# A change to a kernel

A Trainium2 kernel in Tile. Each change is traced through the code before it is run; then its result is given, and at the end why.

## The inputs

From the reference program:

~~~python
D_MODEL = 1024
BATCH = 1
SEQ = 1024
DEPTH = 1
GRID_W = 64
HEAD_DIM = 64
D_MIX = D_MODEL
C_WIDTH = D_MIX // 4
A_WIDTH = ((D_MIX - C_WIDTH) // 2 // HEAD_DIM) * HEAD_DIM
B_WIDTH = D_MIX - C_WIDTH - A_WIDTH
A_HEADS = A_WIDTH // HEAD_DIM
B_HEADS = B_WIDTH // HEAD_DIM
NA_KH = 8
NA_KW = 16
POOL_WINDOWS = (2, 4, 8, 16)
N_POOL_GROUPS = 4
POOL_CH = C_WIDTH // N_POOL_GROUPS
R_W = 32
R_A = 32
R_G = 64
DECAY_SCALE = math.exp(-0.5)
GN_EPS = 64e-5
IN_WIDTH = 3 * A_WIDTH + 3 * B_WIDTH + R_W + R_A + R_G + C_WIDTH
N_GROUPS = 4
EXPERTS_PER_GROUP = 8
N_EXPERTS = N_GROUPS * EXPERTS_PER_GROUP
TOP_K = 2
D_EXPERT = 512
MOE_BLOCK = 128
ALPHA = (2 * DEPTH) ** 0.25
BETA = (8 * DEPTH) ** -0.25
LN_EPS = 1e-5
NEG_INF = -1e30
kernel_name = "hybrid_natten_rwkv7_pool_hmoe_encoder"
~~~

The reference program's inputs, by name, type and shape:

~~~text
x: float32 [1, 1024, 1024]
c: float32 [1, 1024]
w_mod: float32 [1, 1024, 6144]
b_mod: float32 [1, 6144]
w_in: float32 [1, 1024, 2688]
na_rpb: float32 [1, 6, 15, 31]
rw_conv: float32 [1, 3, 1152]
rw_w0: float32 [1, 2, 384]
rw_w_up: float32 [1, 2, 32, 384]
rw_a0: float32 [1, 2, 384]
rw_a_up: float32 [1, 2, 32, 384]
rw_g_up: float32 [1, 64, 384]
rw_k_k: float32 [1, 384]
rw_k_a: float32 [1, 384]
rw_r_k: float32 [1, 6, 64]
rw_gn_gain: float32 [1, 384]
rw_gn_bias: float32 [1, 384]
pool_w: float32 [1, 4, 64, 64]
pool_scale: float32 [1, 256]
w_out: float32 [1, 1024, 1024]
ln1_gain: float32 [1, 1024]
ln1_bias: float32 [1, 1024]
ln2_gain: float32 [1, 1024]
ln2_bias: float32 [1, 1024]
moe_w_group: float32 [1, 1024, 4]
moe_b_group: float32 [1, 4]
moe_w_expert: float32 [1, 1024, 32]
moe_b_expert: float32 [1, 32]
moe_w_gate: float32 [1, 32, 1024, 512]
moe_w_up: float32 [1, 32, 1024, 512]
moe_w_down: float32 [1, 32, 512, 1024]
~~~

## The kernel

This version passes the check below. Parts that the changes do not touch are left out, as marked.

~~~python
import itertools
import math
from contextlib import ExitStack, nullcontext
import numpy as np
import concourse.bass as bass
import concourse.tile as tile
from concourse import mybir
F32 = mybir.dt.float32
F32R = mybir.dt.float32r
I32 = mybir.dt.int32
AF = mybir.ActivationFunctionType
OP = mybir.AluOpType
AX = mybir.AxisListType
PSUM = bass.MemoryType.PSUM
DRAM = bass.MemoryType.DRAM
D = 1024
S = 1024
# ... lines 18 to 24 left out
NB, NPRE, NX, NY, NP = 3, 3, 2, 2, 50
# ... lines 26 to 28 left out
def _consts():
# ... lines 30 to 91 left out
    add("ecol", np.stack([p, 4 * p, np.where(p < NPRE, p, 0), p >= NPRE, p == 0], axis=1))
    add("m3", np.broadcast_to((128 * np.arange(8)[:, None] + np.array([0, 32, 64])).reshape(1, 24), (128, 24)))
    add("before", np.broadcast_to(2 * np.arange(1, 16) + (3 - NPRE), (128, 15)))
# ... lines 95 to 107 left out
class Builder:
# ... lines 109 to 152 left out
    def load_w(self, wp, c0, to=None):
# ... lines 154 to 157 left out
        hi, lo = ((to or wp).tile([128, D], F32, name=n, bufs=3).bitcast(F32R).rearrange("p (k n) -> p k n", k=8)
# ... lines 159 to 180 left out
    def phase1(self):
# ... lines 182 to 185 left out
        self.wd = dt("wd", 2, 3, 128, 2, 1040)
# ... lines 187 to 189 left out
        with ExitStack() as ctx:
# ... lines 191 to 197 left out
            with pool("xs", 2, side="right") as xs:
# ... lines 199 to 209 left out
                for tt in range(8):
                    xt = (xs.tile([128, D], F32, name="xt", bufs=XTB) if tt < XTB else
                          wp.tile([128, D], F32, name=("w_h", "w_l")[tt % 2]))
# ... lines 213 to 343 left out
    def norm_rows(self, pool, src, sums, junk, dst, gain, bias, alone, out_sum):
        nc, n = self.nc, -1.0 / D
# ... lines 346 to 351 left out
        nc.scalar.activation(mv[:, 2:3], mv[:, 1:2], AF.Sqrt, bias=self.eps[:, 0:1], scale=1.0 / D)
# ... lines 353 to 382 left out
    def pool_branch(self, st, ps, g, h):
# ... lines 384 to 388 left out
        W = S + 16
        a = st.tile([128, W], F32, name="pa", bufs=1)
        b = st.tile([128, W], F32, name="pb", bufs=1)
        nc.vector.tensor_add(a[:, 1:W], h[:, 0:W - 1], h[:, 1:W])
        cur, other, lo, hi = a, b, 1, W
# ... lines 394 to 408 left out
        y = st.tile([128, W], F32, name="pa", bufs=1)[:, 0:S]
# ... lines 410 to 451 left out
    def lora(self, ps, lb):
        nc, C = self.nc, self.C
        for d in range(2):
# ... lines 455 to 462 left out
            for ct in range(3):
# ... lines 464 to 479 left out
                nc.sync.dma_start(self.wd[d, ct], wf)
# ... lines 481 to 490 left out
    def natten(self, hp, at, ps):
# ... lines 492 to 494 left out
        for h in range(2):
            src = bass.AP(tensor=self.rpbd.tensor, offset=self.rpbd.offset + (2 * hp + h) * 15 * 8192 + 63,
# ... lines 497 to 568 left out
    def rwkv_prep(self, hp, pp, ps, exact):
# ... lines 570 to 618 left out
        for d in range(2):
            incl = slice(1, 65) if d == 0 else slice(0, 64)
            excl = slice(0, 64) if d == 0 else slice(1, 65)
            for nh in range(2):
                ns = slice(512 * nh, 512 * nh + 512)
                wa = pp.tile([128, 2, 8, 65], F32, name="wa", bufs=2)
                nc.sync.dma_start(wa.rearrange("p a c j -> p a (c j)"), self.wd[d, hp][:, :, 520 * nh:520 * nh + 520])
# ... lines 626 to 684 left out
    def rwkv_solve(self, am, rp, first=False):
# ... lines 686 to 701 left out
        T = rp.tile([128, 32, 32], F32, name="T")
# ... lines 703 to 717 left out
    def rwkv_inverse(self, am, t, rp, tp, ps):
# ... lines 719 to 737 left out
        for g in range(4):
            lo, y1 = self.lo, self.y1
# ... lines 740 to 747 left out
            for h in range(2):
                for b in range(2):
                    nc.scalar.activation(y1[Q(h, b), :, Q(h, 1 - b)], py[Q(h, b), :, 0:32], AF.Copy, scale=-1.0)
            px = ps.tile([128, 4, 64], F32, name="g")
            for j in range(4):
                c = 4 * g + j
                nc.tensor.matmul(px[:, j], y1[:, j], te[:, c:c + 2].rearrange("p c s -> p (c s)"), start=True, stop=True)
# ... lines 755 to 758 left out
    def rwkv_scan(self, hp, am, tt, rp, ps, after, yp=None):
# ... lines 760 to 782 left out
        def direction(d):
            B, K = slice(64 * d, 64 * d + 64), slice(64 - 64 * d, 128 - 64 * d)
            at = lambda step: divmod(step if d == 0 else 15 - step, 4)
            def start(step):
                g, j = at(step)
# ... lines 788 to 790 left out
                for h in range(2):
                    nc.tensor.matmul(p[B, 0, H[h]], am[:, j, h, B], sv[:, j, H[h]], start=h == 0, stop=step == 0,
                                     skip_group_check=True)
                return p
            def output(step, p, S0):
                g, j = at(step)
# ... lines 797 to 814 left out
            for step in range(16):
                g, j = at(step)
                zr, sv, bt = group(d, g)
                if j == (2 if d == 0 else 1) and step < 12:
# ... lines 819 to 825 left out
                if S0 is not None and step < 15:
# ... lines 827 to 837 left out
                last = step, p, S0
                if step == 15:
# ... lines 840 to 842 left out
                pn = start(step + 1)
                yield
                sn = self.sn[d][step % 2]
# ... lines 846 to 852 left out
                yield "step"
            output(*last)
        def run():
# ... lines 856 to 858 left out
            while live:
                ends = 0
                for it in list(live):
# ... lines 862 to 865 left out
                    ends += got == "step"
# ... lines 867 to 904 left out
    def phase3_weights(self, p3, wp, mk):
        nc, I = self.nc, self.I
        self.wo = []
        for k in range(8):
            w = mk.tile([128, D], F32, name=("m_l", "m_h")[k % 2])
            r = 128 * (0, 1, 2, 3, 4, 6, 7, 5)[k]
            nc.sync.dma_start(w, I["w_out"][0, r:r + 128, :])
            self.wo.append(self.split(wp, w, [128, D], f"wo{k}", 1, (nc.gpsimd, nc.vector)[WOE[k]]))
        self.rows = p3.tile([128, 3, D], F32, name="rows")
        nc.sync.dma_start(self.rows[:, 2], self.rows_d[2])
        for i, nm in enumerate(("ln1_gain", "ln1_bias")):
            nc.sync.dma_start(self.rows[:, i], I[nm][0:1, :].to_broadcast([128, D]))
# ... lines 917 to 922 left out
    def phase3(self, p3, wo, mk, ps):
        nc, tc, I, C = self.nc, self.tc, self.I, self.C
        rows = self.rows
        with ExitStack() as ctx:
# ... lines 927 to 935 left out
            row1 = wk.tile([128, D], F32, name="row1", bufs=1)
            g1 = wk.tile([128, D], F32, name="g1", bufs=1)
            def load(tt):
                ts = slice(128 * tt, 128 * tt + 128)
                m = mk.tile([128, 7, 128], F32, name="m", bufs=MB)
                got = nc.sync.dma_start(m, self.mixd[:, :, ts].rearrange("k p t -> p k t")).ins
                t = wk.tile([128, D], F32, name="t", bufs=4)
                nc.sync.dma_start(t, I["x"][0, ts, :])
                if tt == 0:
                    nc.sync.dma_start(g1, self.rows_d[0])
                    nc.sync.dma_start(row1, self.rows_d[1])
                return m, t, got
            loaded = [load(tt) for tt in range(LA)]
            alone = lambda tt: tt >= ALONE
            def project(tt):
                if tt + LA < 8:
                    loaded.append(load(tt + LA))
                m, t, got = loaded[tt]
                mh, ml = (mk.tile([128, D], F32, name=n).bitcast(F32R).rearrange("p (k t) -> p k t", k=8)
# ... lines 955 to 976 left out
            def norms(tt, x1, sm, cum):
                ts = slice(128 * tt, 128 * tt + 128)
                u = wk.tile([128, D], F32, name="u", bufs=3)
# ... lines 980 to 1013 left out
    def route_tile(self, tt, pl, cum, wk, ps):
# ... lines 1015 to 1065 left out
        if cum is not None:
            new = tile(32, "cum")
            V.tensor_add(new, cum, A)
            return new
        return A
    def router(self, tc):
        nc, I = self.nc, self.I
        self.rtc = tc
        with ExitStack() as ctx:
            p = ctx.enter_context(tc.tile_pool(name="rt", bufs=1))
            ps = ctx.enter_context(tc.tile_pool(name="psr", bufs=2, space=PSUM))
            self.expert_load(2, (self.wg[2], self.wu[2], self.wd[2]), range(3))
            self.route(p, ps)
    def route(self, p, ps):
# ... lines 1080 to 1091 left out
        low = p.tile([1, NPRE], I32, name="low")
        for x in range(NPRE):
# ... lines 1094 to 1106 left out
        V.scalar_tensor_tensor(nB, C["kbase"], NPRE - 0.5, nB, op0=OP.is_gt, op1=OP.mult)
# ... lines 1108 to 1110 left out
        V.tensor_scalar(tot[:, 1:2], tot[:, 1:2], float(NPRE - 1), None, op0=OP.add)
# ... lines 1112 to 1116 left out
        V.tensor_scalar(col(5), col(3), 2.0, float(3 - NPRE) + 4096.0, op0=OP.mult, op1=OP.add)
# ... lines 1118 to 1142 left out
        V.tensor_scalar(w[E, 0:15], C["before"][E], col(1), None, op0=OP.is_le)
# ... lines 1144 to 1147 left out
        V.scalar_tensor_tensor(col(2), col(1), float(NPRE), col(2), op0=OP.add, op1=OP.add)
# ... lines 1149 to 1181 left out
        w3, ty, ex = T(24), T(8), T(8)
        V.tensor_scalar(w3[E], C["m3"][E], cnt[E, 32:33], None, op0=OP.is_lt)
        V.tensor_reduce(ty[E], w3[E].rearrange("p (a b) -> p a b", b=3), axis=AX.X, op=OP.add)
        V.tensor_scalar(ex[E], ty[E], 1.0, None, op0=OP.min)
        V.scalar_tensor_tensor(ty[E], ex[E], ec(1), ty[E], op0=OP.mult, op1=OP.add)
# ... lines 1187 to 1195 left out
        V.tensor_tensor(cl[:, 0:NPRE], cl[:, 0:NPRE], low, op=OP.max)
# ... lines 1197 to 1199 left out
        new = p.tile([1, NP], I32, name="new")
        V.tensor_tensor(new[:, 0:NP - NB], ce[:, NB:NP], ce[:, 0:NP - NB], op=OP.not_equal)
        V.tensor_tensor(cl[:, NB:NP], cl[:, NB:NP], new[:, 0:NP - NB], op=OP.mult)
# ... lines 1203 to 1222 left out
    def mixer(self, ctx, tc):
# ... lines 1224 to 1229 left out
        with pool("ps2", space=PSUM) as ps0:
            with ExitStack() as left:
# ... lines 1232 to 1234 left out
                with pool("ri", side="right") as ri, pool("at", side="right") as at:
                    self.lo = ri.tile([128, 4, 128], F32, name="lo")
                    self.y1 = ri.tile([128, 4, 128], F32, name="y1")
                    self.sn = [[rp.tile([128, 128], F32, name=f"sn{d}{i}") for i in range(2)] for d in range(2)]
                    for t in [self.lo, self.y1] + self.sn[0] + self.sn[1]:
# ... lines 1240 to 1262 left out
    def plan(self, am, ri, rp, ps, bank, fill):
# ... lines 1264 to 1277 left out
        for hp in range(3):
            y, scan = then
            for i, _ in enumerate(scan):
                if hp and i == OUT:
                    self.rwkv_out(*old, rp, ps, ri)
# ... lines 1283 to 1298 left out
            if hp < 2:
                old = hp, y
# ... lines 1301 to 1303 left out
    def experts(self):
# ... lines 1305 to 1308 left out
        wg, wu, wd = self.wg, self.wu, self.wd
        idx, code, ident, xg = self.idx, self.code, self.C["ident"], self.xg
        y = sb("m_y", [128, NY, D])
        o = _CONST_COLS["bdones"][0]
        assert _CONST_COLS["iota128"][0] - o >= D + 160
        g2, ls = self.cst[:, o:o + D], self.cst[:, o + D:o + D + 160].rearrange("p (t n) -> p t n", t=8)
# ... lines 1315 to 1318 left out
        of = [w[:, i] for w in (wd[0], wd[1]) for i in range(4)]
# ... lines 1320 to 1324 left out
        junk = wd[2][:, 0]
# ... lines 1326 to 1328 left out
        py = [pt(f"m_py{i}") for i in range(2)]
        sems = {}
        names = ["T0", "T1", "xh", "xl", "hH", "lH", "hD", "lD", "fH", "fD", "hl", "fin", "sil", "h", "ht", "hs", "y0", "y1", "e0", "e1", "late", "g2", "o"]
        names += [f"l{i}" for i in range(8)] + ["x1a", "x1b", "tail_pe", "tail_act", "tail_dve"]
        names += [f"{w}{b}" for w in "GUD" for b in range(NB)]
# ... lines 1334 to 1336 left out
        sem = sems.__getitem__
        W = [I["moe_w_gate"][0], I["moe_w_up"][0], I["moe_w_down"][0]]
# ... lines 1339 to 1354 left out
        def go_on(e, g, new, end, step):
            if g + 1 < SURE:
                step(g + 1)
            elif g + 1 == NP:
                end()
            else:
                with e.If(new == 0):
                    end()
                with e.If(new > 0):
                    step(g + 1)
        def pipeline(e, rows, head, down, turn):
            def step(g, old, c):
                new = size(e, g + 1) if g + 1 < NP else None
                by_size(e, c, lambda t: head(g, t))
                if new is not None:
                    by_size(e, new, lambda t: rows(g + 1, t))
                if g and down:
                    by_size(e, old, lambda t: down(g - 1, t))
                if turn:
                    by_size(e, c, lambda t: turn(g, t))
                go_on(e, g, new, lambda: down and by_size(e, c, lambda t: down(g, t)), lambda k: step(k, c, new))
            c = size(e, 0)
            by_size(e, c, lambda t: rows(0, t))
            step(0, None, c)
        def wait(e, name, v):
            if v > 0:
                e.wait_ge(sem(name), v)
        def part(g, H, k):
            b, r = g % NB, (k if H else 8 + k) % RING
            return (wgu[b][:, :, k] if H else wd[b][:, k].rearrange("p (i n) -> p i n", i=2)), rh[:, r], rl[:, r]
        def free(e, g, H, k, end):
            if H and k >= RING:
                wait(e, "fH", 8 * g + k - RING + 1)
            elif H:
                wait(e, "fH", 8 * g - 1 + min(k, 1))
                if k < 2:
                    wait(e, "fD", 3 * (g - 2) + k + 2)
                else:
                    wait(e, "y1", g - 1)
            elif k == 3:
                wait(e, "fD", 3 * g + 1)
            else:
                wait(e, "fH", 8 * g + 8 if end else 8 * g + 14 + k)
                if end:
                    wait(e, "y1", g)
        def slices(e, g, c, which, end=False):
            if which is None:
                return
            with e.If(c == 3):
                for H, k in which:
                    w, hi, lo = part(g, H, k)
                    n = 8 * g + k + 1 if H else 4 * g + k + 1
                    x = "H" if H else "D"
                    if e is self.act:
                        if k == 0:
                            for y in "GU" if H else "D":
                                e.wait_ge(sem(f"{y}{g % NB}"), 16 * (g // NB + 1))
                        free(e, g, H, k, end)
                        e.copy(hi, w).then_inc(sem("h" + x), 1)
                    else:
                        e.wait_ge(sem("h" + x), n)
                        e.tensor_sub(lo, w, hi.bitcast(F32)).then_inc(sem("l" + x), 1)
        def split_pipeline(e, rows, head, out, turn):
            H = lambda *ks: [(1, k) for k in ks]
            Dn = lambda *ks: [(0, k) for k in ks]
            def step(g, old, c):
                new = size(e, g + 1) if g + 1 < NP else None
                slices(e, g, c, H(3, 4, 5, 6, 7))
                if g:
                    slices(e, g - 1, old, Dn(0, 1, 2))
                by_size(e, c, lambda t: head(g, t))
                if new is not None:
                    by_size(e, new, lambda t: rows(g + 1, t))
                if g:
                    slices(e, g - 1, old, Dn(3))
                if new is not None:
                    slices(e, g + 1, new, H(0, 1))
                if g and out:
                    by_size(e, old, lambda t: out(g - 1, t))
                if new is not None:
                    slices(e, g + 1, new, H(2))
                turn(g, c)
                def end():
                    slices(e, g, c, Dn(0, 1, 2, 3), True)
                    if out:
                        by_size(e, c, lambda t: out(g, t))
                go_on(e, g, new, end, lambda k: step(k, c, new))
            c = size(e, 0)
            by_size(e, c, lambda t: rows(0, t))
            slices(e, 0, c, H(0, 1, 2))
            step(0, None, c)
        tail = self.tail_plan(sem, yall, x1a, of, ls, gain, bias, [(pgu[0], pgu[1]), tuple(pT), tuple(py)], junk)
        with nc.Block() as blk:
            @blk.sync
            def _(e):
                sent = []
                def load(dst, src, name, n, on=None):
                    if len(sent) >= 2:
                        e.wait_ge(*sent[-2])
                    e.dma_start(dst, src, cond=on).then_inc(sem(name), 16)
                    sent.append((sem(name), 16 * n))
                def finish(g):
                    for x in sent[-3:]:
                        e.wait_ge(*x)
                    wait(e, "T1", g + 1)
                    for i, n in enumerate(("ln2_gain", "ln2_bias")):
                        e.dma_start(self.late[:, i], I[n][0:1, :].to_broadcast([128, D])).then_inc(sem("late"), 16)
                    wait(e, "fH", 8 * (g - (g - 2) % NB + 1))
                    for i, w in enumerate((wg[2], wu[2])):
                        e.dma_start(w.rearrange("p (t k) n -> p t (k n)", k=2),
                                    self.x1d[512 * i:512 * i + 512, :].rearrange("(t p) d -> p t d", p=128)
                                    ).then_inc(sem("x1" + "ab"[i]), 16)
                    for k in range(g - NY + 1, g + 1):
                        wait(e, f"sc{k % NY}", 16 * (k // NY + 1))
# ... lines 1469 to 1494 stand in the diff
                e.wait_ge(sem("o"), 128)
            @blk.gpsimd
            def _(e):
                off = lambda a: bass.IndirectOffsetOnAxis(ap=a, axis=0)
                c = []
                def gather(g, c):
                    by_size(e, c, lambda t: e.indirect_dma_start(
                        out=xg[0:t, g % NX], out_offset=None, in_=self.u2d, in_offset=off(idx[0:t, g:g + 1]),
                        bounds_check=S - 1, oob_is_err=False).then_inc(sem(f"xg{g % NX}"), 16))
                def rows_out(g, c):
                    def send(t):
                        e.wait_ge(sem("e0"), g + 1)
                        e.wait_ge(sem("e1"), g + 1)
                        e.indirect_dma_start(
                            out=self.ys_d, out_offset=off(idx[0:t, NP + g:NP + g + 1]), in_=y[0:t, g % NY], in_offset=None,
                            bounds_check=2 * S + NPRE - 1, oob_is_err=False).then_inc(sem(f"sc{g % NY}"), 16)
                    by_size(e, c, send)
                def landed(g):
                    wait(e, f"sc{g % NY}", 16 * (g // NY + 1))
                def refill(g, c):
                    wait(e, "T1", g - NX + 1)
                    gather(g, c)
                def step(g, c):
                    k = g + 1 + NX
                    if k < NP:
                        c = c + [size(e, k)]
                        if_any(e, c[-1], k, lambda: refill(k, c[-1]))
                    rows_out(g, c[0])
                    go_on(e, g, c[1] if g + 1 < NP else None, lambda: [landed(k) for k in range(g - NY + 1, g + 1)],
                          lambda k: step(k, c[1:]))
                for g in range(NX + 1):
                    c.append(size(e, g))
                    refill(g, c[g])
                step(0, c)
            @blk.tensor
            def _(e):
                mm = e.matmul
                def rows(g, t):
                    e.wait_ge(sem(f"xg{g % NX}"), 16 * (g // NX + 1))
                    for hf in range(2):
                        for j in range(4):
                            k = 4 * hf + j
                            i = e.transpose(pT[hf][:, t * j:t * j + t], xg[0:t, g % NX, k:D:8], ident[0:t, 0:t])
                        i.then_inc(sem(f"T{hf}"), 1)
                def parts(b, t):
                    return (((0, wu[b], 0), (64, wg[b], 0)) if t == 64 else
                            ((0, wu[b], 0), (32, wu[b], 256), (64, wg[b], 0), (96, wg[b], 256)))
                def passes(g, H, k, out, hi, lo, first, last, done):
                    _, wh, wl = part(g, H, k)
                    n, x = (8 * g + k + 1, "H") if H else (4 * g + k + 1, "D")
                    e.wait_ge(sem("h" + x), n)
                    for l in (hi, lo):
                        for i in range(2):
                            mm(out[i], l, wh[:, i], start=first and l is hi, stop=False)
                    e.wait_ge(sem("l" + x), n)
                    for i in range(2):
                        done(i, mm(out[i], hi, wl[:, i], start=False, stop=last))
                def head(g, t):
                    b, n = g % NB, g // NB + 1
                    e.wait_ge(sem("xh"), 2 * g + 2)
                    e.wait_ge(sem("xl"), 2 * g + 2)
                    if t == 128:
                        for k in range(8):
                            passes(g, 1, k, pgu, xTr[:, k], xTl[:, k], k == 0, k == 7,
                                   lambda i, m: m.then_inc(sem("fH"), 1) if i else None)
                    else:
                        e.wait_ge(sem(f"G{b}"), 16 * n)
                        e.wait_ge(sem(f"U{b}"), 16 * n)
                        n = 8 * t
                        for k in range(8):
                            for o, w, c in parts(b, t):
                                i = mm(pgu[0][o:o + t, 0:n], xT[:, k, 0:t], w[:, k, c:c + n], start=k == 0, stop=k == 7)
                        i.then_inc(sem("fH"), 8)
                def turn(g, t):
                    e.wait_ge(sem("h"), 2 * g + 2)
                    n, r = (512, 128) if t == 128 else (8 * t, 64)
                    for j in range(n // 128):
                        i = e.transpose(ph[:, r * j:r * j + r], h[0:r, 128 * j:128 * j + 128], ident[0:r, 0:r])
                    i.then_inc(sem("ht"), 1)
                def down(g, t):
                    b = g % NB
                    e.wait_ge(sem("hs"), g + 1)
                    wait(e, "e0", g)
                    wait(e, "e1", g)
# ... lines 1579 to 1588 left out
                    else:
                        e.wait_ge(sem(f"D{b}"), 16 * (g // NB + 1))
                        n = 8 * t
                        for a in range(64 // t):
                            for j in range(n // 128):
                                f = a * n // 128 + j
                                for o in range(0, 128, t):
                                    c = o // t * n
                                    i = mm(py[0][o:o + t, 0:n], hT[:, 64 * j + t * a:64 * j + t * a + t],
                                           wd[b][:, f, c:c + n], start=f == 0, stop=f == 3)
# ... lines 1599 to 1618 left out
            def out(e, g, t, q):
# ... lines 1620 to 1627 left out
                else:
# ... lines 1629 to 1632 left out
                    if q:
                        e.sem_inc(sem("lD"), 4)
                        e.sem_inc(sem("hl"), 1)
                i.then_inc(sem(f"e{q}"), 1)
            @blk.scalar
            def _(e):
                self.act = e
                def head(g, t):
# ... lines 1641 to 1645 left out
                    else:
                        e.activation(sil[0:64, 0:8 * t], pgu[0][64:128, 0:8 * t], AF.Silu).then_inc(sem("sil"), 2)
                        e.sem_inc(sem("hH"), 8)
                def turn(g, t):
# ... lines 1650 to 1652 left out
                    if t != 128:
                        e.sem_inc(sem("hD"), 4)
# ... lines 1655 to 1658 left out
            def _(e):
                def head(g, t):
# ... lines 1661 to 1665 left out
                    else:
# ... lines 1667 to 1669 left out
                        e.sem_inc(sem("lH"), 8)
# ... lines 1671 to 1675 left out
                e.sem_inc(sem("fin"), 1)
                tail(e, "dve")
        ctx.close()
    def tail_plan(self, sem, yall, x1a, of, ls, gain, bias, banks, junk):
# ... lines 1680 to 1684 left out
        dg, eps = self.wd[2][:, 2:4].rearrange("p a (j n) -> p (a j) n", n=128), self.leps
        gates = self.gtw.rearrange("p j t -> p (j t)")
        ident, alpha = self.C["ident"], self.wd[2][:, 1, 0:128]
        hs = [slice(0, 512), slice(512, D)]
# ... lines 1689 to 1710 left out
        def mean(tt):
            op("dve", "mean", tt, [("sum1", tt)], lambda e: e.tensor_scalar(
                col(tt, 12), col(tt, 0), col(tt, 1), -1.0 / D, op0=OP.add, op1=OP.mult))
# ... lines 1714 to 1719 left out
        def deviation(tt):
            op("act", "sq", tt, [("mean", tt)], lambda e: e.activation(junk, of[tt], AF.Square, bias=col(tt, 12),
                                                                      accum_out=col(tt, 13)))
            op("act", "sd", tt, [("sq", tt)], lambda e: e.activation(col(tt, 14), col(tt, 13), AF.Sqrt, bias=eps,
                                                                    scale=1.0 / D))
# ... lines 1725 to 1768 left out
def build(nc, I, out):
    dram = lambda n, shape, dt=F32: nc.dram_tensor(n, shape, dt, kind="Internal").ap()
    b = Builder(nc, I, out)
    b.x1d = dram("x1_s", (S, D))
    b.u2d = dram("u2_s", (S, D))
    b.ys_d = dram("ys_s", (2 * S + NPRE, D))
    b.rows_d = dram("rows_s", (4, 128, D))
# ... lines 1776 to 1786 left out
    with ExitStack() as ctx:
# ... lines 1788 to 1802 left out
        n -= NX * D + 3 * 512
        assert n >= 0
        b.xg = sbr("m_xg", [128, NX, D])
# ... lines 1806 to 1811 left out
        b.wg, b.wu, b.wd = zip(*[b.expert_views(w[:, 0:12288].rearrange("p (i n) -> p i n", i=3)) for w in ws])
# ... lines 1813 to 1820 left out
def kernel(**inputs):
# ... lines 1822 to 1825 left out
    for name in _INS + ["consts"]:
        a = _CONSTS if name == "consts" else np.ascontiguousarray(inputs[name])
        arrays[f"in_{name}_dram"] = a
        I[name] = nc.dram_tensor(f"in_{name}_dram", a.shape, mybir.dt.from_np(a.dtype), kind="ExternalInput").ap()
    out = nc.dram_tensor("out_0_dram", (1, S, D), F32, kind="ExternalOutput").ap()
# ... lines 1831 to 1833 left out
~~~

## The check

Each version is built for the chip and then run in the instruction-level simulator with its race detector on. The run must end, and the outputs must be finite and agree with the reference within bounds. A version can fail by a data race, a semaphore race, a deadlock, NaN or inf, wrong values, a read of memory that it has not written, or a refusal by the build. The simulator fills memory that was never written with NaN and refuses most reads of bytes that still belong to an earlier tile. Tile gives a tile its slot at its first write; tiles of one tag take their slots in the order in which the code first writes them, while other ready work may be reordered; a deadlock over slots is found when the kernel is built.

## Change 1, to the kernel above

~~~diff
--- before.py
+++ after.py
@@ -1469,26 +1469,38 @@
                     for tt in range(8):
                         e.dma_start(yall[tt], self.ys_d[256 * tt:256 * tt + 256, :].rearrange("(t j) n -> t j n", j=2)
                                     ).then_inc(sem(f"l{tt}"), 16)
-                def step(g):
+                def load_down(g, ex):
+                    if g < NPRE:
+                        e.sem_inc(sem(f"D{g}"), 16)
+                    else:
+                        wait(e, "y1", max(g - NB + 1, 0))
+                        load(wd[g % NB], W[2][bass.ds(ex[1], 1)].rearrange("o (j p) n -> p (o j) n", p=128),
+                             f"D{g % NB}", g // NB + 1, ex[0])
+                def step(g, old):
                     b, n = g % NB, g // NB + 1
                     new = size(e, g + 1) if SURE <= g + 1 < NP else None
+                    ex = None
                     if g < NPRE:
-                        for x in "GUD":
+                        for x in "GU":
                             e.sem_inc(sem(f"{x}{b}"), 16)
                     else:
                         on = e.snap(e.value_load(code[0:1, 2 * NP + g:2 * NP + g + 1], min_val=0, max_val=1)) > 0
                         ev = e.snap(e.value_load(code[0:1, NP + g:NP + g + 1], min_val=0, max_val=31))
+                        ex = on, ev
                         gu = lambda w: w[bass.ds(ev, 1)].rearrange("o (p k) n -> p (o k) n", k=8)
                         wait(e, "fH", 8 * max(g - NB + 1, 0))
                         load(wg[b], gu(W[0]), f"G{b}", n, on)
                         load(wu[b], gu(W[1]), f"U{b}", n, on)
-                        wait(e, "y1", max(g - NB + 1, 0))
-                        load(wd[b], W[2][bass.ds(ev, 1)].rearrange("o (j p) n -> p (o j) n", p=128), f"D{b}", n, on)
+                    if g:
+                        load_down(g - 1, old)
                     m = len(sent)
-                    go_on(e, g, new, lambda: finish(g), step)
+                    def end():
+                        load_down(g, ex)
+                        finish(g)
+                    go_on(e, g, new, end, lambda k: step(k, ex))
                     del sent[m:]
                 e.dma_start(g2, self.rows_d[3]).then_inc(sem("g2"), 16)
-                step(0)
+                step(0, None)
                 for tt in range(8):
                     e.wait_ge(*tail.at("add", tt))
                     e.dma_start(self.out[0, 128 * tt:128 * tt + 128, :], of[tt]).then_inc(sem("o"), 16)
~~~

### Trace

1. The diff, in order.
   - Hunk part a adds `load_down(g, ex)`. For g < 3 it increments D{g} by 16. Otherwise it waits on y1 and loads `wd[g % NB]` through `load`, which appends to `sent`.
   - Part b gives `step` the argument `old`, and `ex` carries the register values `on` and `ev` of block g. For g < 3 only G and U are bumped.
   - Part c removes the y1 wait and the wd load from the place after the wu load. `load_down(g - 1, old)` takes that place when g > 0.
   - Part d replaces the lambda `finish(g)` with `end()`, which calls `load_down(g, ex)` and then `finish(g)`. The recursion becomes `step(k, ex)`, and the start `step(0, None)`.
   - Touched: the sync queue, semaphores G, U, D, y1 and fH, buffers wg, wu and wd, and the Python list `sent`. No PSUM bank, shape or pool tag changes.

2. First trips with NB = 3, NPRE = 3.
   - Step 0 bumps G0 and U0 and issues no down load.
   - Step 1 bumps G1 and U1, then D0. Step 2 bumps G2 and U2, then D1.
   - Step 3 waits `fH` >= 8 * 1 = 8, which is head 0 done, and loads wg[0] and wu[0] to G0 and U0 = 32. Then `load_down(2)` bumps D2.
   - Step 4 waits fH >= 16, loads slot 1, then `load_down(3)` waits y1 >= 1 and loads wd[0] to D0 = 32.
   - Each D count is reached once and in block order, as `16 * (g // NB + 1)` expects.

3. Is wd overwritten too early? `load_down(k)` waits `y1` >= k - 2, which is the output of block k-3, the last user of slot k % 3. That is the old expression with the block's own number, so the guard moved along with its load. The write is ordered after the readers.

4. Can the new order starve the PE?
   - `load_down(g-1)` stands behind the wait `fH` >= 8(g-2), which is head g-3.
   - For t == 128 the ring makes head g-3 depend on down of block g-5: `wait(e, "fD", 3 * (g - 2) + k + 2)`, with g replaced by g-3.
   - D(g-5) was issued in step g-4, earlier on this queue.
   - y1 >= g-3 for `load_down(g-1)` needs down of block g-4, whose D load was issued in step g-3. No cycle arises among these engine waits.

5. Are `ex` and `old` the values of the right block? `step(k, ex)` passes block g's pair to step g+1, which uses it in `load_down(g, old)`. They come from `e.snap`, and the defining code precedes the nested `e.If`. At g = 3, `old` is None, but block 2 takes the `g < NPRE` branch and never indexes it. The two extra live values add register demand; the number available is not printed, so no fault is drawn from it.

6. What does the throttle wait for in straight-line code? `load` has `if len(sent) >= 2: e.wait_ge(*sent[-2])`. In an unconditional middle step with g > 4, `sent` ends with G(g-1), U(g-1), D(g-2). G(g) waits U(g-1), U(g) waits D(g-2), and D(g-1) waits G(g). All were issued earlier, so these waits are satisfied.

7. What does `sent` hold across the conditional branches? `go_on` traces both branches in Python, in this order: `with e.If(new == 0): end()`, then `with e.If(new > 0): step(g + 1)`. The deletion `del sent[m:]` runs only after `go_on` returns, so after both. The old `finish(g)` used `e.dma_start` directly and appended nothing, so the list was clean when the second branch was traced. The new `end()` calls `load_down(g, ex)`, which calls `load` and appends (D{g%3}, 16*(g//3+1)).

8. Run by hand with g = 20 as an example of a conditional step, g + 1 = 21.
   - After step 20's own loads, `sent` ends with G(20), U(20), D(19); m is taken here.
   - The `new == 0` branch traces D(20), appending (D2, 16 * 7 = 112).
   - The `new > 0` branch then traces step 21. Its G load waits `sent[-2]`, which is D(19): already issued, fine. It appends G(21).
   - Its U load waits `sent[-2]`, now the phantom entry D2 >= 112.
   - In this branch the D(20) load of the other branch was never executed. The real D(20) is issued by `load_down(20, old)`, which follows the U(21) load on the same sync queue.

9. Could something else raise D2 to 112? D is incremented only by `load_down`'s `sem_inc` for g < 3 and by its load, both on sync. Blocks 2, 5, ..., 17 bring D2 to 96. The sync queue therefore waits for its own later instruction, and no line closes this. PE and ACT then stall for U and D of blocks 21 and 20.

10. Is a conditional step with `new > 0` reached?
    - SURE's value is left out, but `size(e, g + 1) if SURE <= g + 1 < NP` and the `e.If` pair exist for SURE below 50.
    - 1024 tokens with two choices fill at least 16 blocks of 128, a minimum only when few experts are chosen.
    - With 32 experts, ordinary routing opens about one block per used expert, so the count should go past any bound safe for all routings. The first conditional step then hangs, provided its g is at least 3. For a smaller g, `load_down` appends nothing and the next steps hit it instead.

11. Remaining place: `finish` waits `sent[-3:]`, which in the last block is U(g), D(g-1), D(g), all issued in that branch. Inside `end()` the list is right.

12. Weighing. The reordered loads keep their buffer guards and counts, so no race is found. The phantom `sent` entry makes the sync engine wait on a down load that it issues only afterwards, on every schedule, once a conditional block is non-empty. The only uncertainty is the unprinted SURE and the routing. The forecast is a hang.

Verdict before the run: it deadlocks (chance of passing: 4 in 100).

### Result

The version deadlocked.

~~~text
DeadlockException: Deadlock detected!
simulate(): machine quiescent with 42 timeline(s) still parked — deadlock:
  core 0 I-11494: parked on SemWait { wait: SyncWait { sync_type: semaphore, id: 142, ant_name: Some("m_D0"), wait_mode: sem_ge_imm, wait_value: Some(96), wait_reg: None }, receive_overhead_ns: 0 }
  core 0 I-15036: parked on SemWait { wait: SyncWait { sync_type: semaphore, id: 118, ant_name: Some("m_e0"), wait_mode: sem_ge_imm, wait_value: Some(15), wait_reg: None }, receive_overhead_ns: 8 }
  core 0 I-22104: parked on SemWait { wait: SyncWait { sync_type: semaphore, id: 104, ant_name: Some("m_hH"), wait_mode: sem_ge_imm, wait_value: Some(129), wait_reg: None }, receive_overhead_ns: 29 }
~~~

## Trying a fix

Steps 7 to 9 found this fault. `m_D0` at 96 is D(15), since 16 * (15 // 3 + 1) = 96; the phantom precedes U(16). `m_hH` 129 belongs to block 16, and `m_e0` 15 likely to `rows_out(14)`. A repair must drop the entry inside `end()`, after `finish(g)`.

~~~diff
--- before.py
+++ after.py
@@ -1498,4 +1498,5 @@
                         load_down(g, ex)
                         finish(g)
+                        del sent[m:]
                     go_on(e, g, new, end, lambda k: step(k, ex))
                     del sent[m:]
~~~

`finish(g)` still waits for U(g), D(g-1) and D(g), and afterwards the list is cut back to `m`, so U(16) waits for D(14), already issued. Each later down load waits for the G load of its own step. No count or buffer guard changes. What remains is a hidden fault in the delayed loads, or too few registers for the live pairs; the build and the run so far speak against both. Chance of passing: 90 in 100.

The patched version passed the check.

The run confirms that the entry left by `end()` was the fault and that the delayed down loads fit the build. The patched version was not run on a chip. The patch cures the fault and gives up nothing: `finish(g)` still reads the full list. One phrase of the forecast is false: "Each later down load waits for the G load of its own step". The down load in `end()` waits for U(g). The "must" in "A repair must drop the entry inside `end()`" is too strong: cutting the list back to `m` just before `step(k, ex)` is traced would drop the same entry.

## Why change 1 failed

A list that is filled while code is traced must match the path that the engine takes, so a branch must not begin with entries that the other branch appended. The rule comes from the code of `load` and `go_on`. Before the change, `finish` issued its DMAs without `load` and appended nothing. The unsatisfiable wait is in the instruction stream, so a chip would hang too (not run).

The trace in hindsight. Steps 7 to 9 decided it, and they hold. Step 8 ran block 20 as an example; the run met the same pattern at block 15. Step 10 rested on the unprinted SURE and a guess about routing. The result settles that a conditional step with `new > 0` is reached, at g = 15. As an earlier conditional step with g of at least 3 would have stopped sooner, SURE is likely 16. Step 3 took the meaning of y1 from left-out lines; the patched version keeps that wait unchanged and passes. Step 5's open question of registers did not stop the build.

To carry over. When a change makes one branch of a both-ways-traced `If` call a helper that appends to a Python list of pending waits, check that the list is restored before the other branch is traced. Otherwise its waits can name an instruction the taken path has not issued.
